# A change to a kernel

A Trainium2 kernel in Tile for eight cores. Each change is traced through the code before it is run; then its result is given, and at the end why.

## The inputs

From the reference program:

~~~python
D_MODEL = 2048
BATCH = 1
SEQ = 256
DEPTH = 1
CHUNK = 64
Q_BLOCK = 128
N_MEM = 256
EPS = 1e-6
ROPE_THETA = 500000.0
FOX_HEADS = 8
FOX_DIM = 128
FOX_W = FOX_HEADS * FOX_DIM
DIFF_HEADS = 4
DIFF_QK_DIM = 64
DIFF_V_DIM = 2 * DIFF_QK_DIM
DIFF_QK_W = DIFF_HEADS * 2 * DIFF_QK_DIM
DIFF_V_W = DIFF_HEADS * DIFF_V_DIM
ROPE_DIM = DIFF_QK_DIM // 4
MEM_HEADS = 4
MEM_DIM = 128
MEM_W = MEM_HEADS * MEM_DIM
D_FF = 5632
IN_SIZES = (FOX_W, FOX_W, FOX_W, FOX_HEADS, DIFF_QK_W, DIFF_QK_W, DIFF_V_W, MEM_W)
D_IN = sum(IN_SIZES)
kernel_name = 'hybrid_gated_fox_diffattn_macaron_block'
_drawn_inputs = setup_float32
def setup_float32(seed: int = 0) -> dict:
    key = jax.random.key(0)
    ks = iter(jax.random.split(key, 48))
    L = DEPTH
    def nrm(shape, fan_in):
        return jax.random.normal(next(ks), shape, jnp.float32) * fan_in ** -0.5
    def gain(n):
        return 1.0 + 0.05 * jax.random.normal(next(ks), (L, n), jnp.float32)
    return {
        'x': jax.random.normal(next(ks), (BATCH, SEQ, D_MODEL), jnp.float32),
        'mem': jax.random.normal(next(ks), (BATCH, N_MEM, D_MODEL), jnp.float32),
        'ffn1_pre_g': gain(D_MODEL),
        'ffn1_w_gate': nrm((L, D_MODEL, D_FF), D_MODEL),
        'ffn1_w_up': nrm((L, D_MODEL, D_FF), D_MODEL),
        'ffn1_w_down': nrm((L, D_FF, D_MODEL), D_FF),
        'ffn1_post_g': gain(D_MODEL),
        'mix_pre_g': gain(D_MODEL),
        'w_in': nrm((L, D_MODEL, D_IN), D_MODEL),
        'fox_f_bias': jax.random.uniform(next(ks), (L, FOX_HEADS), jnp.float32, 1.0, 4.0),
        'diff_lambda_q1': 0.1 * jax.random.normal(next(ks), (L, DIFF_QK_DIM), jnp.float32),
        'diff_lambda_k1': 0.1 * jax.random.normal(next(ks), (L, DIFF_QK_DIM), jnp.float32),
        'diff_lambda_q2': 0.1 * jax.random.normal(next(ks), (L, DIFF_QK_DIM), jnp.float32),
        'diff_lambda_k2': 0.1 * jax.random.normal(next(ks), (L, DIFF_QK_DIM), jnp.float32),
        'diff_head_g': gain(DIFF_V_DIM),
        'mem_norm_g': gain(D_MODEL),
        'w_mem_kv': nrm((L, D_MODEL, 2 * MEM_W), D_MODEL),
        'w_branch_fox': nrm((L, FOX_W, D_MODEL), FOX_W),
        'w_branch_diff': nrm((L, DIFF_V_W, D_MODEL), DIFF_V_W),
        'w_branch_mem': nrm((L, MEM_W, D_MODEL), MEM_W),
        'w_merge_gate': nrm((L, D_MODEL, 3 * D_MODEL), D_MODEL),
        'b_merge_gate': 0.02 * jax.random.normal(next(ks), (L, 3 * D_MODEL), jnp.float32),
        'w_out': nrm((L, D_MODEL, D_MODEL), D_MODEL),
        'mix_post_g': gain(D_MODEL),
        'ffn2_pre_g': gain(D_MODEL),
        'ffn2_w_gate': nrm((L, D_MODEL, D_FF), D_MODEL),
        'ffn2_w_up': nrm((L, D_MODEL, D_FF), D_MODEL),
        'ffn2_w_down': nrm((L, D_FF, D_MODEL), D_FF),
        'ffn2_post_g': gain(D_MODEL),
    }
def setup_float32(seed=0):
    import zlib
    import numpy as np
    out = dict(_drawn_inputs(seed))
    spreads = {}
    factors = {'diff_lambda_q1': 200.0,
     'mem_norm_g': 8.0,
     'b_merge_gate': 8.0,
     'ffn2_post_g': 3.466,
     'diff_lambda_q2': 64.0,
     'diff_lambda_k2': 64.0,
     'diff_head_g': 8.0,
     'fox_f_bias': 3.739}
    for name, (base, spread) in spreads.items():
        noise = np.random.default_rng([zlib.crc32(name.encode()), seed]).standard_normal(out[name].shape)
        drawn = base * np.exp(spread * noise) if base else spread * noise
        out[name] = __import__('jax').numpy.asarray(drawn.astype(out[name].dtype))
    for name, factor in factors.items():
        out[name] = (out[name] * factor).astype(out[name].dtype)
    return out
def setup_inputs():
    return {k: jnp.asarray(v).astype(jnp.bfloat16) for k, v in setup_float32(0).items()}
~~~

## The kernel

This version passes the check below.

~~~python
import numpy as np
import ml_dtypes
from concourse import mybir
import concourse.bass as bass
BF = mybir.dt.bfloat16
F32 = mybir.dt.float32
AF = mybir.ActivationFunctionType
ALU = mybir.AluOpType
AX = mybir.AxisListType
CORES = ("core_a", "core_b", "hbm")
GROUPS = [list(range(8))]
EPS = 1e-6
NEG = -1e30
P = 128
J = 16
FL = 704
def input_shard_spec():
    col = (None, None, CORES)
    row = (None, CORES, None)
    return {
        "ffn1_w_gate": col,
        "ffn1_w_up": col,
        "ffn1_w_down": row,
        "ffn2_w_gate": col,
        "ffn2_w_up": col,
        "ffn2_w_down": row,
        "w_mem_kv": col,
        "w_branch_fox": col,
        "w_branch_diff": col,
        "w_branch_mem": col,
        "w_out": row,
    }
def _tables():
    bf = ml_dtypes.bfloat16
    p = np.arange(P)
    ident = np.eye(P)
    rot = np.zeros((P, P))
    for blk in (0, 64):
        for d in range(8):
            rot[blk + d + 8, blk + d] = -1.0
            rot[blk + d, blk + d + 8] = 1.0
    ones = np.ones((P, P))
    causal = np.where(p[None, :] <= p[:, None], 0.0, NEG)
    sel = (p[:, None] % 16 == np.arange(16)[None, :]).astype(float)
    upper = np.where(p[:, None] <= p[None, :], 1.0, 0.0)
    same_t = (p[:, None] // 8 == p[None, :] // 8) / 2048.0
    cb = np.concatenate([ident, rot, ones, sel, upper, same_t], axis=1).astype(bf)
    pos = np.arange(256, dtype=np.float32)
    inv = (np.float32(500000.0) ** (-np.arange(0, 16, 2, dtype=np.float32) / np.float32(16))).astype(np.float32)
    ang = (pos[:, None] * inv[None, :]).astype(np.float32)
    cos, sin = np.cos(ang).T, np.sin(ang).T
    scal = np.zeros((8, P, 24), np.float32)
    cs = np.zeros((8, P, 2, 256), np.float32)
    um = np.zeros((8, P, 3, P), np.float32)
    for r in range(8):
        cs[r, :, 0] = 1.0
        if r < 4:
            scal[r, :, 0] = 128.0**-0.5
            scal[r, :, 3] = 1.0
            scal[r, :, 8 + 2 * r] = 1.0
            scal[r, :, 16 + 2 * r + 1] = 1.0
            um[r, :, 0] = causal
            um[r, :, 1] = causal
            um[r, :, 2] = NEG
        else:
            for blk in (0, 64):
                for off in (0, 8):
                    cs[r, blk + off : blk + off + 8, 0] = cos
                    cs[r, blk + off : blk + off + 8, 1] = sin
            scal[r, :64, 0] = 64.0**-0.5
            scal[r, 64:, 1] = 64.0**-0.5
            scal[r, :, 2] = 1.0
            scal[r, :, 4] = 0.8
            scal[r, :, 5] = -0.5
            um[r, :, 0] = np.where(p[None, :] // 64 <= p[:, None] // 64, 0.0, NEG)
    return dict(
        cb=cb,
        scal=scal.reshape(8 * P, 24),
        cs=cs.reshape(8 * P, 512),
        um=um.reshape(8 * P, 384).astype(bf),
    )
class Interleaver:
    def __init__(self, free_banks):
        self.t = 0.0
        self.events = {}
        self.tasks = []
        self.free_banks = free_banks
    def add(self, gen, prio):
        self.tasks.append([gen, 0.0, None, prio])
    def fire(self, name, delay=0.0):
        self.events[name] = self.t + delay
    def run(self):
        while self.tasks:
            best = None
            for task in self.tasks:
                gen, ready, cond, prio = task
                if cond is not None:
                    if cond[0] == "ev":
                        if cond[1] not in self.events:
                            continue
                        ready = max(ready, self.events[cond[1]])
                    elif len(self.free_banks) < cond[1]:
                        continue
                key = (0, prio) if ready <= self.t else (1, ready)
                if best is None or key < best[0]:
                    best = (key, ready, task)
            assert best is not None, "no task can run"
            _, ready, task = best
            self.t = max(self.t, ready)
            task[2] = None
            try:
                kind, val = next(task[0]); print("IL", round(self.t), task[0].__name__, task[3], kind, val, len(self.free_banks))
            except StopIteration:
                self.tasks.remove(task)
                continue
            if kind == "pe":
                self.t += val
                task[1] = self.t
            elif kind == "wait":
                task[1] = self.t + val
            elif kind == "until":
                task[1] = val
            elif kind == "prio":
                task[3] = val
            else:
                task[1] = self.t
                task[2] = (kind, val)
def kernel(tc, ins, outs):
    engines = {mybir.EngineType.PE, mybir.EngineType.Activation, mybir.EngineType.DVE, mybir.EngineType.SP}
    with tc.sbuf_pool(name="sb", bufs=1) as pool, tc.psum_pool(name="ps", bufs=1) as pp:
        with tc.sbuf_pool(name="wp", bufs=1) as wp:
            with tc.manual_schedule(engines=engines):
                _body(tc, ins, outs, pool, pp, wp)
def _body(tc, ins, outs, pool, pp, wp):
    nc = tc.nc
    out = outs[0]
    tabs = {k: nc.inline_tensor(v, name=f"tab_{k}") for k, v in _tables().items()}
    sp = nc.sync
    gq = nc.gpsimd
    mm = nc.tensor.matmul
    COL = 0.515
    free_banks = list(range(8))
    il = Interleaver(free_banks)
    held = {}
    def bank(shape, name, dt=F32):
        assert free_banks, "no free PSUM bank for " + name
        i = free_banks.pop(0)
        cnt[0] += 1
        t = pp.tile(shape, dt, name=f"{name}_{cnt[0]}", tag=f"b{i}")
        held[id(t)] = (i, t)
        return t
    def free(t):
        free_banks.append(held.pop(id(t))[0])
    cnt = [0]
    def sb(shape, dt, name, tag=None, bufs=None):
        cnt[0] += 1
        n = f"{name}_{cnt[0]}"
        return pool.tile(shape, dt, name=n, tag=tag or n, bufs=bufs)
    def big(name, tag):
        return sb([P, 4096], BF, name, tag=tag)
    def mid(shape, name):
        return sb(shape, BF, name, tag="mid", bufs=3)
    def wt(shape, dt, name, offset):
        cnt[0] += 1
        return wp.tile(shape, dt, name=f"{name}_{cnt[0]}", offset=offset)
    YB = 8 * 4 * FL * 2
    DB = 2 * YB
    table = [None]
    def need(name):
        if table[0] != name:
            nc.scalar.preload_act_table_set(name)
            table[0] = name
    NLE, SILU = "natural_log_exp_and_others", "silu_and_others"
    def act(dst, src, func, **kw):
        if func in (AF.Exp, AF.Ln):
            need(NLE)
        elif func == AF.Silu:
            need(SILU)
        return nc.scalar.activation(dst, src, func, **kw)
    V = nc.vector
    loads = []
    DEPTH = 4
    def load(dst, src, depth=None):
        d = sp.dma_start(out=dst, in_=src)
        loads.append(d)
        if depth and len(loads) > depth:
            tc.add_manual_dep(
                d.ins,
                loads[-1 - depth].ins.name,
                mybir.DependencyInfo(mybir.DependencyClass.Sync, mybir.DependencyReason.DATA),
                reason="short queue ahead of the exchanges",
            )
        return d
    xt = big("x", "bigA")
    xv = xt[:].rearrange("p (h f) -> p h f", h=2)
    xsrc = ins["x"][0].rearrange("(h p) f -> p h f", h=2)
    def load_x(c):
        load(xv[:, :, c * 512 : c * 512 + 512], xsrc[:, :, c * 512 : c * 512 + 512])
    load_x(0)
    cbt = sb([P, 656], BF, "cb")
    grow = sb([P, P], BF, "grow")
    grow1 = sb([16, P], BF, "grow1")
    nc.scalar.dma_start(out=grow1[:], in_=ins["ffn1_pre_g"][:, :].rearrange("o (j p) -> (o j) p", p=P))
    nc.scalar.dma_start(out=cbt[:], in_=tabs["cb"][:, :])
    need(NLE)
    warm = sb([P, 512], BF, "warm", tag="xch", bufs=4)
    V.memset(warm[:], 0.0)
    epst = sb([P, 1], F32, "eps")
    V.memset(epst[:], EPS)
    mean2048 = sb([P, P], BF, "mean2048")
    V.memset(mean2048[:], 1.0 / 2048)
    mean128 = sb([P, P], BF, "mean128")
    V.memset(mean128[:], 1.0 / 128)
    onesf = sb([P, P], F32, "onesf")
    V.memset(onesf[:], 1.0)
    gains = ["ffn1_post_g", "mix_pre_g", "mix_post_g", "ffn2_pre_g"]
    for i, g in enumerate(gains):
        gq.dma_start(out=grow[i * 16 : i * 16 + 16, :], in_=ins[g][:, :].rearrange("o (j p) -> (o j) p", p=P))
    gq.dma_start(out=grow[70:71, :], in_=ins["diff_head_g"][:, :])
    gpid = gq.partition_id()
    bm = ins["b_merge_gate"][0, :].rearrange("(i r m p) -> i r m p", i=3, r=8, m=2)
    for i in range(3):
        gq.dma_start(out=grow[64 + 2 * i : 66 + 2 * i, :], in_=bm[i, bass.ds(gpid, 1), :, :].rearrange("a m p -> (a m) p"))
    scal = sb([P, 24], F32, "scal")
    gq.dma_start(out=scal[:], in_=tabs["scal"][bass.ds(gpid * P, P), :])
    xo = wt([32, 2048], BF, "xo", YB + 28928)
    for h in range(2):
        gq.dma_start(out=xo[h * 16 : h * 16 + 16, :], in_=ins["x"][0, bass.ds(gpid * 16 + h * 128, 16), :])
    sil = sb([P, 2, 6, P], BF, "sil")
    gmem_b = sb([P, 16], BF, "gmemb")
    gq.dma_start(out=gmem_b[:], in_=ins["mem_norm_g"][0, :].rearrange("(p j) -> p j", j=16))
    fb8 = sb([P, 8], BF, "fb8")
    gq.dma_start(out=fb8[:], in_=ins["fox_f_bias"][0:1, :].to_broadcast([P, 8]))
    lamv = sb([1, 4, 64], BF, "lamv")
    for i, n in enumerate(["diff_lambda_q1", "diff_lambda_k1", "diff_lambda_q2", "diff_lambda_k2"]):
        gq.dma_start(out=lamv[:, i, :], in_=ins[n][:, :])
    def load_gu(wg, wu, base, order, tiles, depth=None, before=None):
        gv = ins[wg][0].rearrange("(j p) f -> p j f", p=P)
        uv = ins[wu][0].rearrange("(j p) f -> p j f", p=P)
        for c in order:
            if before:
                before(c)
            t = wt([P, 2, 2 * FL], BF, f"{wg}{c}", base + c * 8 * FL)
            for q in (0, 1) if c == 0 and not depth else (slice(0, 2),):
                load(t[:, q, 0:FL], gv[:, 2 * c : 2 * c + 2, :][:, q, :], depth)
                load(t[:, q, FL:], uv[:, 2 * c : 2 * c + 2, :][:, q, :], depth)
            tiles[c] = t
    def load_down(wn, tiles, depth=None):
        for n in range(4):
            t = wt([P, 6, 512], BF, f"{wn}{n}", DB + n * 6144)
            cols = slice(n * 512, n * 512 + 512)
            load(t[64:128, 0, :], ins[wn][0, 0:64, cols], depth)
            wv = ins[wn][0, 64:704, cols].rearrange("(u p) f -> p u f", p=P)
            for u in (0, 2, 4) if depth else (0,):
                n_u = min(2, 5 - u) if depth else 5
                load(t[:, 1 + u : 1 + u + n_u, :], wv[:, u : u + n_u, :], depth)
            tiles[n] = t
    gu1, wd1 = [None] * 8, [None] * 4
    memh = []
    def before_gu1(c):
        if c in (2, 4, 5):
            load_x({2: 1, 4: 2, 5: 3}[c])
        if c == 5:
            for h in range(2):
                t = wt([P, 2048], BF, "mem", YB + 33024 + h * 4096)
                load(t[:], ins["mem"][0, h * 128 : h * 128 + 128, :])
                memh.append(t[:])
    load_gu("ffn1_w_gate", "ffn1_w_up", 0, range(8), gu1, before=before_gu1)
    wkv = wt([P, J, P], BF, "wkv", YB + 24832)
    load(wkv[:], ins["w_mem_kv"][0].rearrange("(p j) f -> p j f", j=J))
    load_down("ffn1_w_down", wd1)
    pid = sp.partition_id()
    two = sp.snap(pid >= 4)
    base = sp.snap(pid * 128 + ((pid >= 1) + (pid >= 2) + (pid >= 3)) * 128)
    win = wt([P, J, 6 * P + 8], BF, "win", YB)
    wiv = ins["w_in"][0].rearrange("(j p) f -> p j f", p=P)
    def load_win(slot, n, off):
        for j in range(0, 16, 4):
            load(win[:, j : j + 4, slot * P : slot * P + n], wiv[:, j : j + 4, bass.ds(off, n)], DEPTH)
    load_win(0, P, base + two * 2184)
    load_win(2, 256, base + two * 1672 + 1024)
    load_win(4, 256, base + two * 1160 + 2048)
    load(win[:, :, 6 * P : 6 * P + 8], wiv[:, :, 3072:3080], 3)
    load_win(1, P, base + two * 3592 + 128)
    cst = sb([P, 2, 256], F32, "cs")
    load(cst[:], tabs["cs"][bass.ds(pid * P, P), :].rearrange("p (a t) -> p a t", a=2), 3)
    umt = sb([P, 3, P], BF, "um")
    load(umt[:], tabs["um"][bass.ds(pid * P, P), :].rearrange("p (a t) -> p a t", a=3), 3)
    wgv = ins["w_merge_gate"][0].rearrange("(j p) (i f) -> p j i f", p=P, i=3)
    wgate = []
    for i in range(3):
        t = wt([P, J, 256], BF, f"wgate{i}", i * 8192)
        for j in range(0, 16, 4):
            load(t[:, j : j + 4, :], wgv[:, j : j + 4, i, bass.ds(pid * 256, 256)], 3)
        wgate.append(t)
    wbr = wt([P, 16, 256], BF, "wbr", 24576)
    wfv = ins["w_branch_fox"][0].rearrange("(k p) f -> p k f", p=P)
    load(wbr[:, 0:4, :], wfv[:, 0:4, :], DEPTH)
    load(wbr[:, 4:8, :], wfv[:, 4:8, :], DEPTH)
    load(wbr[:, 8:12, :], ins["w_branch_diff"][0].rearrange("(k p) f -> p k f", p=P), DEPTH)
    load(wbr[:, 12:16, :], ins["w_branch_mem"][0].rearrange("(k p) f -> p k f", p=P), DEPTH)
    wo = wt([P, 2, 2048], BF, "wo", 32768)
    for k in range(2):
        for n in (0, 1024):
            load(wo[:, k, n : n + 1024], ins["w_out"][0, k * P : k * P + P, n : n + 1024], DEPTH)
    selc = wt([P, 8, P], BF, "selc", 40960)
    gfin_b = wt([P, 256], BF, "gfinb", 43008)
    gsrc = ins["ffn2_post_g"][0, :].rearrange("(c d) -> c d", c=8)
    load(gfin_b[:], gsrc.unsqueeze(0).to_broadcast([16, 8, 256]), DEPTH)
    gu2, wd2 = [None] * 8, [None] * 4
    ident, rotm, ones, sel = cbt[:, 0:128], cbt[:, 128:256], cbt[:, 256:384], cbt[:, 384:400]
    upper = sb([P, P], F32, "upper")
    identf = sb([P, P], F32, "identf")
    same_t = sb([P, P], F32, "samet")
    nc.gpsimd.tensor_copy(upper[:], cbt[:, 400:528])
    nc.gpsimd.tensor_copy(same_t[:], cbt[:, 528:656])
    nc.gpsimd.tensor_copy(identf[:], ident)
    upper, identf, same_t = upper[:], identf[:], same_t[:]
    wps = bank([P, 512], "warm")
    for _ in range(6):
        mm(wps[:], lhsT=warm[:, 0:128], rhs=warm[:], start=True, stop=True)
    free(wps)
    def rstd_into(dst, src):
        act(dst, src, AF.Ln, bias=epst[:])
        act(dst, dst, AF.Exp, scale=-0.5)
    def transpose_step(src, diags, gain, dst, j2, blk):
        ps = bank([P, 2, 256], "tp")
        for q in range(2):
            for h in range(2):
                mm(ps[:, q, h * 128 : h * 128 + 128], lhsT=blk(src[h], j2 * 2 + q), rhs=diags[h][:, 0:P], start=True, stop=True)
        for q in range(2):
            j = j2 * 2 + q
            if q == 0:
                act(dst[:, j, :], ps[:, q, :], AF.Copy, scale=gain[:, j : j + 1])
            else:
                V.tensor_scalar(dst[:, j, :], ps[:, q, :], gain[:, j : j + 1], None, op0=ALU.mult)
        free(ps)
    def gu_lhs(gu, j, m):
        w = gu[j // 2][:, j % 2, :]
        o = 640 if m == 10 else (m % 2) * 768 + (m // 2) * P
        return w[:, o : o + P]
    h1 = big("h1", "bigB")
    h1v = h1[:].rearrange("p (j t) -> p j t", j=J)
    gps = bank([P, 1024], "gps", BF)
    nc.tensor.transpose(gps[:, 0:16], grow1[:], ident[0:16, 0:16])
    g1T = sb([P, 16], F32, "g1T")
    V.tensor_copy(g1T[:], gps[:, 0:16])
    free(gps)
    xs_ = [xv[:, 0, :], xv[:, 1, :]]
    idents = [cbt, cbt]
    ag_s = sb([P, 1], F32, "ags")
    fbs = sb([P, 8], F32, "fbs")
    xss = sb([P, 2, 4], F32, "xss")
    xjk = mid([P, 2048], "xjunk")
    rbc = sb([P, 256], F32, "rbc", tag="yg", bufs=1)
    def x_step(j2):
        transpose_step(xs_, idents, g1T, h1v, j2, lambda s, j: s[:, j * P : j * P + P])
        if j2 % 2 == 1:
            c = j2 // 2
            cols = slice(c * 512, c * 512 + 512)
            act(xjk[:, 0:512], xs_[0][:, cols], AF.Square, accum_out=xss[:, 0, c : c + 1])
            V.scalar_tensor_tensor(xjk[:, 1024:1536], xs_[1][:, cols], 1.0, xs_[1][:, cols], op0=ALU.mult, op1=ALU.mult, accum_out=xss[:, 1, c : c + 1])
    def scale_diag(sums, dg):
        xr = sb([P, 2], F32, "xrs")
        V.tensor_reduce(xr[:], sums[:], axis=AX.X, op=ALU.add)
        V.tensor_scalar(xr[:], xr[:], 1.0 / 2048, None, op0=ALU.mult)
        rstd_into(xr[:], xr[:])
        for h in range(2):
            V.tensor_scalar(dg[:, h, :], ident, xr[:, h : h + 1], None, op0=ALU.mult)
    def scale_bcast(dst, dg):
        yield "banks", 1
        rps = bank([P, 2, P], "rbc")
        for h in range(2):
            mm(rps[:, h, :], lhsT=onesf[:], rhs=dg[:, h, :], start=True, stop=True)
        act(dst, rps[:].rearrange("p h t -> p (h t)"), AF.Copy)
        free(rps)
        yield "pe", 500
    def transpose_gains():
        gps = bank([P, 1024], "gps", BF)
        nc.tensor.transpose(gps[:, 0:71], grow[0:71, :], ident[0:71, 0:71])
        V.tensor_copy(gT[:], gps[:, 0:71])
        free(gps)
        V.scalar_tensor_tensor(ag_s[:], hg, scal[:, 4:5], scal[:, 3:4], op0=ALU.mult, op1=ALU.add)
        V.tensor_copy(fbs[:], fb8[:])
    gT = sb([P, 71], F32, "gT")
    gcol = {g: gT[:, i * 16 : i * 16 + 16] for i, g in enumerate(gains)}
    bmT = gT[:, 64:70]
    hg = gT[:, 70:71]
    xT = sb([P, 512], F32, "xT")
    def gate_up(gu, moving, order, ko, ac, sl):
        yield "banks", 3
        bk = [bank([P, 4, P], "gu2") for _ in range(3)]
        def one(m, i):
            mm(
                bk[m // 4][:, m % 4, :],
                lhsT=gu_lhs(gu, order[i], m),
                rhs=moving(order[i]),
                start=(i == 0 and m % 4 == 0),
                stop=(i == J - 1),
                skip_group_check=True,
            )
        for i in range(ko):
            for m in range(11):
                one(m, i)
            yield "pe", 11 * 128 * COL
        need(SILU)
        for b in (2, 0, 1):
            nm = min(4, 11 - 4 * b)
            for m in range(4 * b, 4 * b + nm):
                for i in range(ko, J):
                    one(m, i)
                    if i % 8 == 7:
                        yield "pe", min(8, J - ko) * 128 * COL
            v = bk[b]
            if b == 2:
                act(sl[64:128, 4, :], v[0:64, 0, :], AF.Silu)
                act(sl[0:64, 5, :], v[64:128, 0, :], AF.Silu)
                act(sl[64:128, 5, :], v[0:64, 2, :], AF.Silu)
                V.tensor_tensor(ac[:, 5, :], sl[:, 5, :], v[:, 1, :], op=ALU.mult)
            else:
                k = 2 * b
                act(sl[64:128, k : k + 2, :], v[0:64, 0:4:2, :], AF.Silu)
                act(sl[0:64, k + 1 : k + 3, :], v[64:128, 0:4:2, :], AF.Silu)
                if b == 0:
                    V.tensor_tensor(ac[64:128, 0, :], sl[64:128, 0, :], bk[2][64:128, 2, :], op=ALU.mult)
                    V.tensor_tensor(ac[:, 1, :], sl[:, 1, :], v[:, 1, :], op=ALU.mult)
                else:
                    V.tensor_tensor(ac[:, 2, :], sl[:, 2, :], bk[0][:, 3, :], op=ALU.mult)
                    V.tensor_tensor(ac[:, 3:5, :], sl[:, 3:5, :], v[:, 1:4:2, :], op=ALU.mult)
        for t in bk:
            free(t)
    gbanks = [bank([P, 2, 256], "gu") for _ in range(6)]
    KO = 12
    xdg = sb([P, 2, P], F32, "xdg", tag="xg", bufs=1)
    mdg = wt([P, 2, P], F32, "mdg", YB + 42240)
    rmem = wt([P, 256], F32, "rmem", YB + 41216)
    mss = sb([P, 2, 4], F32, "mss")
    def gu_mm(j, m, start, stop):
        mm(gbanks[m // 2][:, m % 2, :], lhsT=gu_lhs(gu1, j, m), rhs=h1v[:, j, :], start=start, stop=stop, skip_group_check=True)
    def done(gen):
        for _ in gen:
            pass
    for c in range(8):
        w = wkv[:, 2 * c : 2 * c + 2, :]
        nc.gpsimd.tensor_tensor(w, w, gmem_b[:, 2 * c : 2 * c + 2].unsqueeze(2).to_broadcast([P, 2, P]), op=ALU.mult)
    x_step(0)
    x_step(1)
    for j in range(KO):
        for m in range(11):
            gu_mm(j, m, j == 0 and m % 2 == 0, False)
        if j in (1, 3, 5, 7, 8, 9):
            x_step({1: 2, 3: 3, 5: 4, 7: 5, 8: 6, 9: 7}[j])
        if j == 9:
            scale_diag(xss, xdg)
        if j == 10:
            for c in range(4):
                cols = slice(c * 512, c * 512 + 512)
                act(xjk[:, 0:512], memh[0][:, cols], AF.Square, accum_out=mss[:, 0, c : c + 1])
                V.scalar_tensor_tensor(xjk[:, 1024:1536], memh[1][:, cols], 1.0, memh[1][:, cols], op0=ALU.mult, op1=ALU.mult, accum_out=mss[:, 1, c : c + 1])
            scale_diag(mss, mdg)
    done(scale_bcast(rbc[:], xdg))
    transpose_gains()
    need(SILU)
    act1 = sb([P, 6, 256], BF, "acts", tag="acts")
    pend = []
    sl1 = sil[:].rearrange("p a k t -> p (a k t)").rearrange("p (k t) -> p k t", k=6)
    for k in (5, 0, 1, 2, 3, 4):
        nm = 1 if k == 5 else 2
        for m in range(2 * k, 2 * k + nm):
            for j in range(KO, J):
                gu_mm(j, m, False, j == J - 1)
        gu = sb([P, 2, 256], BF, "gus", tag="xg" if k == 5 else ("t1", "t2", "gexp")[k % 3], bufs=1)
        V.tensor_tensor(gu[:, 0:nm, :], gbanks[k][:, 0:nm, :], rbc[:].unsqueeze(1).to_broadcast([P, nm, 256]), op=ALU.mult)
        free(gbanks[k])
        if k == 5:
            act(sl1[64:128, 5, :], gu[0:64, 0, :], AF.Silu)
            tail = gu
            continue
        act(sl1[64:128, k, :], gu[0:64, 0, :], AF.Silu)
        act(sl1[0:64, k + 1, :], gu[64:128, 0, :], AF.Silu)
        if pend:
            pend.pop()()
        if k == 0:
            pend.append(lambda: V.tensor_tensor(act1[64:128, 0, :], sl1[64:128, 0, :], tail[64:128, 0, :], op=ALU.mult))
        else:
            pend.append(lambda k=k, prev=prev: V.tensor_tensor(act1[:, k, :], sl1[:, k, :], prev[:, 1, :], op=ALU.mult))
        prev = gu
    pend.pop()()
    V.tensor_tensor(act1[:, 5, :], sl1[:, 5, :], prev[:, 1, :], op=ALU.mult)
    need(NLE)
    xops = bank([P, J, 32], "xo")
    for j in range(J):
        mm(xops[:, j, :], lhsT=xo[:, j * P : j * P + P], rhs=ident[0:32, 0:32], start=True, stop=True)
    act(xT[:].rearrange("p (h j t) -> p h j t", h=2, j=J), xops[:].rearrange("p j (h t) -> p h j t", h=2), AF.Copy)
    free(xops)
    def evac(ps, dst, n):
        o = n * 512
        if n == 3:
            act(dst[:, o : o + 256], ps[:, 0:256], AF.Copy)
            V.tensor_copy(dst[:, o + 256 : o + 512], ps[:, 256:512])
        elif n % 2 == 1:
            act(dst[:, o : o + 512], ps[:], AF.Copy)
        else:
            V.tensor_copy(dst[:, o : o + 512], ps[:])
        free(ps)
    def down(actv, wd, h, arrive=None):
        part = sb([P, 2048], BF, "part", tag="xch", bufs=4)
        recv = sb([P, 2048], BF, "recv", tag="xch", bufs=4)
        for n in range(4):
            if arrive:
                yield "until", arrive(n)
            yield "banks", 1
            ps = bank([P, 512], "dn")
            for k in range(6):
                p0 = 64 if k == 0 else 0
                mm(ps[:], lhsT=actv[p0:, k, :], rhs=wd[n][p0:, k, :], start=(k == 0), stop=(k == 5))
                if k == 2:
                    yield "pe", 3 * 512 * COL
            evac(ps, part, n)
            if n == 3:
                all_to_all(part, recv, h)
            yield "pe", 3 * 512 * COL
        return recv
    def all_to_all(part, recv, h):
        with tc.collective(replica_groups=GROUPS, shared_outs=[recv[:]], sems=1, stream=f"a2a{h}") as cc:
            (r,) = cc.sems
            inc = 0
            for i in range(2):
                cols = slice(i * 1024, i * 1024 + 1024)
                inc += cc.remote_dma_broadcast_einops(
                    recv[:, cols], part[:, cols], remote_sem=r, rearrange="R (S p) f -> S (R p) f", sizes=dict(S=8, p=16)
                )
            cc.wait_inc(r, inc, acquire=[recv[:]])
    def all_gather(dst, src, stream):
        with tc.collective(replica_groups=GROUPS, shared_outs=[dst], sems=1, stream=stream) as cc:
            (r,) = cc.sems
            inc = cc.remote_dma_broadcast_einops(dst, src, remote_sem=r, repeat="R p f -> S p R f")
            cc.wait_inc(r, inc, acquire=[dst])
    A2A_NS, AG_NS = 4800, 4000
    def square_sum(src, name):
        sq = sb([P, 256], BF, name, tag="sq", bufs=2)
        act(sq[:], src, AF.Square)
        yield "wait", 600
        yield "banks", 1
        ps = bank([P, 512], "ms")
        for j in range(J):
            mm(ps[:, 0:16], lhsT=mean2048[:], rhs=sq[:, j * 16 : j * 16 + 16], start=(j == 0), stop=(j == J - 1))
        r = sb([P, 16], F32, "rstd", tag="rstd", bufs=4)
        rstd_into(r[:], ps[:, 0:16])
        free(ps)
        yield "pe", 250
        return r
    def bc_j(r):
        return r[:].unsqueeze(1).to_broadcast([P, 16, 16])
    def bc_t(g):
        return g.unsqueeze(2).to_broadcast([P, 16, 16])
    def jt(ap):
        return ap.rearrange("p (j t) -> p j t", j=16)
    def post_norm(recv, xres, gpost, gpre, factor, name):
        yield "banks", 2
        ps = bank([P, 512], "rs")
        for j in range(J):
            mm(ps[:, j * 16 : j * 16 + 16], lhsT=recv[:, j * P : j * P + P], rhs=sel, start=True, stop=True)
        yield "pe", 250
        y = ps[:, 0:256]
        yg = sb([P, 256], F32, "yg", tag="yg", bufs=1)
        V.scalar_tensor_tensor(jt(yg[:]), jt(y), factor, bc_t(gpost), op0=ALU.mult, op1=ALU.mult)
        r = yield from square_sum(y, "sqa")
        free(ps)
        xn = sb([P, 256], F32, name, tag=name, bufs=1)
        V.tensor_tensor(jt(yg[:]), jt(yg[:]), bc_j(r), op=ALU.mult)
        V.tensor_tensor(xn[:], yg[:], xres, op=ALU.add)
        yield "wait", 1300
        xg = sb([P, 256], F32, "xg", tag="xg", bufs=1)
        V.tensor_tensor(jt(xg[:]), jt(xn[:]), bc_t(gpre), op=ALU.mult)
        r2 = yield from square_sum(xn[:], "sqb")
        hb = sb([P, 256], BF, "hb", tag="hb", bufs=2)
        V.tensor_tensor(jt(hb[:]), jt(xg[:]), bc_j(r2), op=ALU.mult)
        return xn, hb
    hmix = big("hmix", "bigB")
    hmv = hmix[:].rearrange("p (h r j t) -> p h r j t", h=2, r=8, j=16)
    kmem = sb([P, 256], BF, "kmemb")
    vmem = sb([P, 2, P], BF, "vmemb")
    a_s, b_s = scal[:, 2:3], scal[:, 3:4]
    lsc = sb([P, 4], F32, "lsc")
    def memory():
        mT = big("mT", "bigA")
        mTv = mT[:].rearrange("p (j t) -> p j t", j=J)
        for j2 in range(8):
            yield "banks", 1
            ps = bank([P, 2, 256], "tp")
            for q in range(2):
                for h in range(2):
                    blk = memh[h].rearrange("t (p j) -> t j p", j=J)[:, 2 * j2 + q, :]
                    mm(ps[:, q, h * P : h * P + P], lhsT=blk, rhs=ident, start=True, stop=True)
            if j2 % 2 == 0:
                act(mTv[:, 2 * j2 : 2 * j2 + 2, :], ps[:], AF.Copy)
            else:
                V.tensor_copy(mTv[:, 2 * j2 : 2 * j2 + 2, :], ps[:])
            free(ps)
            yield "pe", 4 * 128 * COL
            yield "wait", 200
        yield from scale_bcast(rmem[:], mdg)
        yield "wait", 500
        yield "banks", 1
        kps = bank([P, 512], "kmem")
        for j in range(J):
            mm(kps[:, 0:256], lhsT=wkv[:, j, :], rhs=mTv[:, j, :], start=(j == 0), stop=(j == J - 1))
            if j % 4 == 3:
                yield "pe", 4 * 256 * COL
        mine = sb([P, 256], BF, "kvmine", tag="hb", bufs=2)
        V.tensor_tensor(mine[:], kps[:, 0:256], rmem[:], op=ALU.mult)
        free(kps)
        yield "prio", URGENT + 0.5
        yield "ev", "hsent0"
        every = mid([P, 8, 256], "kvall")
        all_gather(every[:], mine[:], "m")
        lw = sb([1, 2, 64], F32, "lw")
        V.tensor_tensor(lw[:], lamv[:, 0:4:2, :], lamv[:, 1:4:2, :], op=ALU.mult)
        ls = sb([1, 2], F32, "ls")
        V.tensor_reduce(ls[:], lw[:], axis=AX.X, op=ALU.add)
        act(ls[:], ls[:], AF.Exp)
        lam1 = sb([1, 1], F32, "lam1")
        V.scalar_tensor_tensor(lam1[:], ls[:, 0:1], 0.2, ls[:, 1:2], op0=ALU.add, op1=ALU.subtract)
        yield "wait", 1500
        yield "banks", 1
        lps = bank([P, 512], "lam")
        mm(lps[:, 0:1], lhsT=onesf[0:1, :], rhs=lam1[:], start=True, stop=True)
        lam = sb([P, 1], F32, "lam")
        V.tensor_scalar(lam[:], lps[:, 0:1], a_s, None, op0=ALU.mult)
        free(lps)
        V.scalar_tensor_tensor(lsc[:, 3:4], lam[:], -1.0, lam[:], op0=ALU.mult, op1=ALU.max)
        V.tensor_scalar(lsc[:, 3:4], lsc[:, 3:4], 1.0, None, op0=ALU.max)
        V.reciprocal(lsc[:, 0:1], lsc[:, 3:4])
        V.scalar_tensor_tensor(lsc[:, 1:2], lam[:], -1.0, lsc[:, 0:1], op0=ALU.mult, op1=ALU.mult)
        V.scalar_tensor_tensor(lsc[:, 2:3], lsc[:, 0:1], EPS, lsc[:, 0:1], op0=ALU.mult, op1=ALU.mult)
        yield "wait", AG_NS
        vpid = V.partition_id()
        head = V.snap(vpid % 4)
        V.tensor_scalar(kmem[:], every[:, bass.ds(head, 1), :].rearrange("p o k -> p (o k)"), a_s, None, op0=ALU.mult)
        vt = sb([P, 256], BF, "vt", tag="vt")
        V.tensor_scalar(vt[:], every[:, bass.ds(head + 4, 1), :].rearrange("p o k -> p (o k)"), a_s, None, op0=ALU.mult)
        yield "wait", 500
        yield "banks", 1
        vps = bank([P, 8, P], "vt", BF)
        for h in range(2):
            nc.tensor.transpose(vps[:, h, :], vt[:, h * P : h * P + P], ident)
        V.tensor_copy(vmem[:], vps[:, 0:2, :])
        free(vps)
        il.fire("mem")
    k0 = sb([P, 256], BF, "k0")
    k1 = sb([P, 256], BF, "k1")
    v0 = sb([P, 2, P], BF, "v0")
    v1 = sb([P, 2, P], BF, "v1")
    lfb = [None, None]
    FS = 128.0**-0.5
    def project(h):
        if h == 1:
            yield "ev", "mem"
        hv = hmv[:, h]
        hc = mid([P, J, P], "hc")
        V.tensor_copy(hc[:].rearrange("p j (r t) -> p r j t", r=8), hv)
        yield "banks", 4
        ps0 = bank([P, 2, P], "qk0")
        ps1 = bank([P, 2, P], "qk1")
        vps = bank([P, 512], "v")
        rps = bank([P, 512], "rot")
        def qk(ps, m, slot):
            for j in range(J):
                mm(ps[:, m, :], lhsT=win[:, j, slot * P : slot * P + P], rhs=hv[:, :, j, :], start=(j == 0), stop=(j == J - 1))
                if j % 8 == 7:
                    yield "pe", 8 * 128 * COL
        yield from qk(ps0, 0, 0)
        yield from qk(ps0, 1, 2)
        raw = sb([P, 2, P], BF, "raw", tag="raw", bufs=2)
        act(raw[:], ps0[:], AF.Copy)
        cb_ = cst[:, 0, h * P : h * P + P].unsqueeze(1).to_broadcast([P, 2, P])
        sb_ = cst[:, 1, h * P : h * P + P].unsqueeze(1).to_broadcast([P, 2, P])
        t1 = sb([P, 2, P], F32, "t1", tag="t1", bufs=1)
        t2 = sb([P, 2, P], F32, "t2", tag="t2", bufs=1)
        V.tensor_tensor(t1[:], ps0[:], cb_, op=ALU.mult)
        for j in range(J):
            mm(vps[:, 0:264], lhsT=hc[:, j, :], rhs=win[:, j, 4 * P : 6 * P + 8], start=(j == 0), stop=(j == J - 1))
            if j % 4 == 3:
                yield "pe", 4 * 264 * COL
        mm(rps[:, 0:256], lhsT=rotm, rhs=raw[:].rearrange("p a t -> p (a t)"), start=True, stop=True)
        yield "pe", 256 * COL
        z8 = sb([P, 8], F32, "z8", tag="z8", bufs=2)
        V.tensor_tensor(z8[:], vps[:, 256:264], fbs[:], op=ALU.add)
        z = sb([P, 8], F32, "z", tag="z", bufs=2)
        V.scalar_tensor_tensor(z[:, 0:8], z8[:], -1.0, z8[:], op0=ALU.mult, op1=ALU.max)
        act(z[:, 0:8], z[:, 0:8], AF.Exp, scale=-1.0)
        act(z[:, 0:8], z[:, 0:8], AF.Ln, bias=1.0)
        act(v0[:, h, :], vps[:, 0:128], AF.Copy)
        V.tensor_tensor(t2[:], rps[:, 0:256].rearrange("p (a t) -> p a t", a=2), sb_, op=ALU.mult)
        free(rps)
        V.tensor_tensor(t1[:], t1[:], t2[:], op=ALU.add)
        qu = sb([P, 2, P], BF, "qu", tag="qu", bufs=2)
        for m in range(2):
            V.tensor_scalar(qu[:, m, :], t1[:, 0, :], scal[:, m : m + 1], None, op0=ALU.mult)
        V.tensor_copy(k0[:, h * P : h * P + P], t1[:, 1, :])
        V.scalar_tensor_tensor(z[:], z8[:], 0.0, z[:], op0=ALU.min, op1=ALU.subtract)
        zz = sb([P, 2, 8], F32, "zz", tag="zz", bufs=2)
        V.tensor_tensor(zz[:], scal[:, 8:24].rearrange("p (s f) -> p s f", s=2), z[:].unsqueeze(1).to_broadcast([P, 2, 8]), op=ALU.mult)
        zr = sb([P, 2], F32, "zr", tag="zr", bufs=2)
        V.tensor_reduce(zr[:], zz[:], axis=AX.X, op=ALU.add, negate=True)
        lf = sb([P, 2, P], F32, f"lf{h}")
        for sl in range(2):
            V.tensor_scalar(lf[:, sl, :], onesf[:], zr[:, sl : sl + 1], None, op0=ALU.mult)
        lfb[h] = lf
        yield from qk(ps1, 0, 1)
        yield from qk(ps1, 1, 3)
        q1 = sb([P, P], BF, "q1", tag="q1", bufs=2)
        act(q1[:], ps1[:, 0, :], AF.Copy, scale=FS)
        free(ps0)
        yield "ev", "mem"
        V.scalar_tensor_tensor(k1[:, h * P : h * P + P], ps1[:, 1, :], b_s, kmem[:, h * P : h * P + P], op0=ALU.mult, op1=ALU.add)
        V.scalar_tensor_tensor(v1[:, h, :], vps[:, 128:256], b_s, vmem[:, h, :], op0=ALU.mult, op1=ALU.add)
        free(ps1)
        free(vps)
        if h == 1:
            il.fire("projected")
        yield "wait", 1000
        return q1, qu
    def softmax(ps, nk, nm):
        mx = sb([P, 1], F32, "mx", tag="mx" + nm, bufs=2)
        V.tensor_reduce(mx[:], ps, axis=AX.X, op=ALU.max, negate=True)
        pr = sb([P, 256], BF, "pr", tag="pr" + nm, bufs=2)
        rs = sb([P, 2], F32, "rs", tag="rs" + nm, bufs=2)
        act(pr[:, 0:nk], ps, AF.Exp, bias=mx[:], accum_out=rs[:, 0:1])
        return pr, rs
    def diag(rs, scalar, nm):
        V.reciprocal(rs[:, 1:2], rs[:, 0:1])
        dg = sb([P, P], BF, "dga", tag="dga" + nm, bufs=2)
        if scalar is None:
            V.tensor_scalar(dg[:], ident, rs[:, 1:2], None, op0=ALU.mult)
        else:
            V.tensor_scalar(dg[:], ident, rs[:, 1:2], scalar, op0=ALU.mult, op1=ALU.mult)
        return dg
    def attend(h, q1, qu):
        y = sb([P, 2, P], BF, "y", tag="ymine", bufs=2)
        nk = P * (h + 1)
        kw = dict(skip_group_check=True)
        def forget(ps, slot):
            if h == 1:
                mm(ps[:, 0:P], lhsT=lfb[0][:, slot, :], rhs=upper, start=False, stop=False, **kw)
                mm(ps[:, P:256], lhsT=lfb[0][:, slot, :], rhs=onesf[:], start=False, stop=False, **kw)
            mm(ps[:, nk - P : nk], lhsT=lfb[h][:, slot, :], rhs=upper, start=False, stop=True, **kw)
        yield "banks", 2
        ups = bank([P, 2, 256], "ul")
        for m in range(2):
            mm(ups[:, m, 0:nk], lhsT=qu[:, m, :], rhs=k0[:, 0:nk], start=(m == 0), stop=False, **kw)
            mm(ups[:, m, nk - P : nk], lhsT=ident, rhs=umt[:, 0, :], start=False, stop=(m == 1), **kw)
        forget(ups[:, 0, :], 0)
        fps = bank([P, 512], "fl")
        if h == 0:
            mm(fps[:, 0:P], lhsT=q1[:], rhs=k1[:, 0:P], start=True, stop=False, **kw)
            mm(fps[:, P:256], lhsT=q1[:], rhs=kmem[:, P:256], start=False, stop=False, **kw)
            mm(fps[:, 0:256], lhsT=ident, rhs=umt[:, 1:3, :].rearrange("p a t -> p (a t)"), start=False, stop=False, **kw)
        else:
            mm(fps[:, 0:256], lhsT=q1[:], rhs=k1[:], start=True, stop=False, **kw)
            mm(fps[:, P:256], lhsT=ident, rhs=umt[:, 1, :], start=False, stop=False, **kw)
        forget(fps, 1)
        yield "pe", 1024 * COL + 900
        u0, r0 = softmax(ups[:, 0, 0:nk], nk, "u0")
        u1, r1 = softmax(ups[:, 1, 0:nk], nk, "u1")
        fp, rf = softmax(fps[:, 0:256], 256, "f")
        d0 = diag(r0, lsc[:, 0:1], "u0")
        d1 = diag(r1, lsc[:, 1:2], "u1")
        df = diag(rf, None, "f")
        free(ups)
        free(fps)
        yield "wait", 2400
        yield "banks", 2
        pt = bank([P, 2, P], "pt")
        for b in range(h + 1):
            mm(pt[:, b, :], lhsT=u0[:, b * P : b * P + P], rhs=d0[:], start=True, stop=False)
            mm(pt[:, b, :], lhsT=u1[:, b * P : b * P + P], rhs=d1[:], start=False, stop=True)
        pu = sb([P, 2, P], BF, "pu", tag="pu", bufs=2)
        V.tensor_copy(pu[:, 0 : h + 1, :], pt[:, 0 : h + 1, :])
        free(pt)
        ptf = bank([P, 2, P], "ptf")
        for b in range(2):
            mm(ptf[:, b, :], lhsT=fp[:, b * P : b * P + P], rhs=df[:], start=True, stop=True)
        pf = sb([P, 2, P], BF, "pf", tag="pf", bufs=2)
        act(pf[:], ptf[:], AF.Copy)
        free(ptf)
        yield "pe", 6 * 128 * COL
        yield "wait", 600
        yield "banks", 2
        yps = bank([P, P], "y")
        for b in range(h + 1):
            mm(yps[:], lhsT=v0[:, b, :], rhs=pu[:, b, :], start=(b == 0), stop=(b == h))
        yfps = bank([P, P], "yf")
        for b in range(2):
            vv = vmem[:, 1, :] if (h == 0 and b == 1) else v1[:, b, :]
            mm(yfps[:], lhsT=vv, rhs=pf[:, b, :], start=(b == 0), stop=(b == 1))
        yield "pe", 4 * 128 * COL
        sq = sb([P, P], BF, "squ", tag="squ", bufs=2)
        act(sq[:], yps[:], AF.Square)
        V.tensor_copy(y[:, 1, :], yfps[:])
        free(yfps)
        yield "wait", 700
        yield "banks", 1
        msp = bank([P, 512], "msu")
        mm(msp[:, 0:P], lhsT=mean128[:], rhs=sq[:], start=True, stop=True)
        rr = sb([P, P], F32, "rr", tag="rr", bufs=1)
        act(rr[:], msp[:, 0:P], AF.Ln, bias=lsc[:, 2:3])
        act(rr[:], rr[:], AF.Exp, scale=scal[:, 5:6])
        free(msp)
        V.scalar_tensor_tensor(y[:, 0, :], yps[:], ag_s[:], rr[:], op0=ALU.mult, op1=ALU.mult)
        free(yps)
        yall = mid([P, 8, 256], "yall")
        all_gather(yall[:], y[:].rearrange("p a t -> p (a t)"), f"ag{h}")
        if h == 0:
            il.fire("sent0")
        yield "wait", 1500 + AG_NS
        return yall
    gate_out = [[None, None], [None, None]]
    def gates(h):
        hv = hmv[:, h]
        yield "ev", f"hmix{h}"
        raw = []
        for m in range(2):
            yield "banks", 2
            ps = bank([P, 3, P], "gt")
            for i in range(3):
                for j in range(J):
                    mm(ps[:, i, :], lhsT=wgate[i][:, j, m * P : m * P + P], rhs=hv[:, :, j, :], start=(j == 0), stop=(j == J - 1))
                    if j % 8 == 7:
                        yield "pe", 8 * 128 * COL
            raw.append(ps)
        yield "ev", f"sent{h}"
        for m in range(2):
            e = sb([P, 3, P], F32, "gexp", tag="gexp", bufs=1)
            for i in range(3):
                V.tensor_scalar(e[:, i, :], raw[m][:, i, :], bmT[:, 2 * i + m : 2 * i + m + 1], -43.0, op0=ALU.add, op1=ALU.max)
            free(raw[m])
            act(e[:], e[:], AF.Exp, scale=-1.0)
            act(e[:], e[:], AF.Ln, bias=1.0)
            g = sb([P, 3, P], BF, "gate", tag="gate", bufs=4)
            act(g[:], e[:], AF.Exp, scale=-1.0)
            gate_out[h][m] = g
        il.fire(f"gates{h}")
    def merge(h, yall):
        mg = sb([P, 2, P], BF, "mg", tag="mg", bufs=2)
        for m in range(2):
            yield "banks", 2
            ps = bank([P, 3, P], "br")
            for i, (f, n) in enumerate([(0, 8), (8, 4), (12, 4)]):
                for k in range(n):
                    r, sl = (k // 2, k % 2) if i == 0 else (4 + k, i - 1)
                    mm(ps[:, i, :], lhsT=wbr[:, f + k, m * P : m * P + P], rhs=yall[:, r, sl * P : sl * P + P], start=(k == 0), stop=(k == n - 1))
                yield "pe", n * 128 * COL
            pr = sb([P, 3, P], F32, "mprod", tag="gexp", bufs=1)
            V.tensor_tensor(pr[:], ps[:], gate_out[h][m][:], op=ALU.mult)
            free(ps)
            V.tensor_tensor(pr[:, 0, :], pr[:, 0, :], pr[:, 1, :], op=ALU.add)
            V.tensor_tensor(mg[:, m, :], pr[:, 0, :], pr[:, 2, :], op=ALU.add)
        yield "wait", 1200
        part = sb([P, 2048], BF, "pmix", tag="xch", bufs=4)
        recv = sb([P, 2048], BF, "rmix", tag="xch", bufs=4)
        for n in range(4):
            yield "banks", 1
            ps = bank([P, 512], "wo")
            for m in range(2):
                mm(ps[:], lhsT=mg[:, m, :], rhs=wo[:, m, n * 512 : n * 512 + 512], start=(m == 0), stop=(m == 1))
            evac(ps, part, n)
            if n == 3:
                all_to_all(part, recv, h)
            yield "pe", 1024 * COL
        return recv
    gfin = wt([P, 256], F32, "gfin", 43520)
    URGENT, BULK = 0, 10
    def half(h):
        yield "prio", BULK + h
        yield "wait", 1300
        rc = yield from down(act1[:, :, h * P : h * P + P], wd1, h)
        yield "prio", URGENT + h
        yield "wait", A2A_NS
        x1, hb = yield from post_norm(rc, xT[:, h * 256 : h * 256 + 256], gcol["ffn1_post_g"], gcol["mix_pre_g"], 0.5, f"x1{h}")
        all_gather(hmix[:, h * 2048 : h * 2048 + 2048].rearrange("p (r f) -> p r f", r=8), hb[:], f"ag{h}")
        il.fire(f"hmix{h}", 1000 + AG_NS)
        il.fire(f"hsent{h}")
        yield "wait", 1000 + AG_NS
        yield "prio", URGENT + 4 + h
        q = yield from project(h)
        yield "prio", URGENT + h
        yall = yield from attend(h, *q)
        yield "ev", f"gates{h}"
        rc = yield from merge(h, yall)
        yield "wait", A2A_NS
        x2, hb = yield from post_norm(rc, x1[:], gcol["mix_post_g"], gcol["ffn2_pre_g"], 1.0, f"x2{h}")
        if h == 0:
            h2s.append(big("h2", "bigA"))
        h2 = h2s[0]
        all_gather(h2[:, h * 2048 : h * 2048 + 2048].rearrange("p (r f) -> p r f", r=8), hb[:], f"ag{h}")
        if h == 0:
            il.fire("sent1")
        xs = sb([P, 2, 16, 8], F32, "xs", tag="xs", bufs=1)
        act(xs[:], x2[:].rearrange("p (c b t) -> p b t c", c=8, b=2), AF.Copy)
        if h == 0:
            V.tensor_scalar(gfin[:], gfin_b[:], 0.5, None, op0=ALU.mult)
            nc.gpsimd.memset(selc[:], 0.0)
            for c in range(8):
                nc.gpsimd.tensor_copy(selc[:, c, :].rearrange("p (t k) -> p t k", k=8)[:, :, c], sel)
        yield "wait", 1000
        yield "banks", 1
        ps = bank([P, 2, P], "xr")
        for b in range(2):
            nc.tensor.transpose(ps[:, b, :], xs[:, b].rearrange("p t c -> p (t c)"), identf)
        xr = sb([P, 256], F32, "xr", tag=f"x1{h}", bufs=1)
        act(xr[:], ps[:].rearrange("p b d -> p (b d)"), AF.Copy)
        free(ps)
        yield "pe", 430
        yield "wait", AG_NS
        yield "prio", BULK + h
        hv = h2[:].rearrange("p (h r j t) -> p h r j t", h=2, r=8, j=16)[:, h]
        order = [2 * c + q for c in range(7, -1, -1) for q in range(2)]
        yield from gate_up(gu2, lambda j: hv[:, :, j, :], order, 12 if h == 0 else 0, act2[:, h], sil[:, h])
        need(NLE)
        yield "wait", 900
        rc = yield from down(act2[:, h], wd2, h)
        yield "prio", URGENT + 2 + h
        yield "wait", A2A_NS
        yield "banks", 2
        ps = bank([P, 512], "fin")
        for c in range(8):
            mm(ps[:, 0:256], lhsT=selc[:, c, :], rhs=rc[:, c * 256 : c * 256 + 256], start=(c == 0), stop=(c == 7))
        yield "pe", 2048 * COL
        jk = sb([P, 256], BF, "jk2", tag="sq", bufs=2)
        ss = sb([P, 1], F32, "ssf", tag="ssf", bufs=2)
        act(jk[:], ps[:, 0:256], AF.Square, accum_out=ss[:])
        yg = sb([P, 256], F32, "ygf", tag="yg", bufs=1)
        V.tensor_tensor(yg[:], ps[:, 0:256], gfin[:], op=ALU.mult)
        free(ps)
        yield "wait", 700
        sps = bank([P, 512], "sst")
        mm(sps[:, 0:1], lhsT=same_t, rhs=ss[:], start=True, stop=True)
        yield "pe", 300
        r = sb([P, 1], F32, "rf", tag="rf", bufs=2)
        rstd_into(r[:], sps[:, 0:1])
        free(sps)
        ob = sb([P, 256], BF, "ob", tag="hb", bufs=2)
        V.scalar_tensor_tensor(ob[:], yg[:], r[:], xr[:], op0=ALU.mult, op1=ALU.add)
        fin = mid([P, 8, 256], "finall")
        all_gather(fin[:], ob[:], f"ag{h}")
        sp.dma_start(
            out=out[0, h * 128 : h * 128 + 128, :].rearrange("(r t) (c d) -> (t c) r d", r=8, c=8),
            in_=fin[:],
        )
    def ffn2_loads():
        yield "ev", "mem"
        load_gu("ffn2_w_gate", "ffn2_w_up", YB, range(7, 5, -1), gu2, 3)
        load_down("ffn2_w_down", wd2, DEPTH)
        yield "ev", "projected"
        load_gu("ffn2_w_gate", "ffn2_w_up", YB, range(5, -1, -1), gu2, 3)
    h2s = []
    act2 = sb([P, 2, 6, P], BF, "act2", tag="acts")
    il.add(ffn2_loads(), -1)
    il.add(half(0), 0)
    il.add(half(1), 1)
    il.add(memory(), BULK + 0.5)
    il.add(gates(0), URGENT + 4.5)
    il.add(gates(1), BULK + 3)
    il.run()
~~~

## The check

Each version is built for the chip and then run in the instruction-level simulator with its race detector on. The run must end, and the outputs must be finite and agree with the reference within bounds. A version can fail by a data race, a semaphore race, a deadlock, NaN or inf, wrong values, a read of memory that it has not written, or a refusal by the build. The simulator fills memory that was never written with NaN and refuses most reads of bytes that still belong to an earlier tile. Tile gives a tile its slot at its first write; tiles of one tag take their slots in the order in which the code first writes them, while other ready work may be reordered; a deadlock over slots is found when the kernel is built.

## Change 1, to the kernel above

~~~diff
--- before.py
+++ after.py
@@ -223,6 +223,7 @@
         gq.dma_start(out=grow[64 + 2 * i : 66 + 2 * i, :], in_=bm[i, bass.ds(gpid, 1), :, :].rearrange("a m p -> (a m) p"))
     scal = sb([P, 24], F32, "scal")
     gq.dma_start(out=scal[:], in_=tabs["scal"][bass.ds(gpid * P, P), :])
+    xjk = wt([P, 1024], BF, "xjunk", YB)
     xo = wt([32, 2048], BF, "xo", YB + 28928)
     for h in range(2):
         gq.dma_start(out=xo[h * 16 : h * 16 + 16, :], in_=ins["x"][0, bass.ds(gpid * 16 + h * 128, 16), :])
@@ -351,7 +352,6 @@
     ag_s = sb([P, 1], F32, "ags")
     fbs = sb([P, 8], F32, "fbs")
     xss = sb([P, 2, 4], F32, "xss")
-    xjk = mid([P, 2048], "xjunk")
     rbc = sb([P, 256], F32, "rbc", tag="yg", bufs=1)
     def x_step(j2):
         transpose_step(xs_, idents, g1T, h1v, j2, lambda s, j: s[:, j * P : j * P + P])
@@ -359,7 +359,7 @@
             c = j2 // 2
             cols = slice(c * 512, c * 512 + 512)
             act(xjk[:, 0:512], xs_[0][:, cols], AF.Square, accum_out=xss[:, 0, c : c + 1])
-            V.scalar_tensor_tensor(xjk[:, 1024:1536], xs_[1][:, cols], 1.0, xs_[1][:, cols], op0=ALU.mult, op1=ALU.mult, accum_out=xss[:, 1, c : c + 1])
+            V.scalar_tensor_tensor(xjk[:, 512:1024], xs_[1][:, cols], 1.0, xs_[1][:, cols], op0=ALU.mult, op1=ALU.mult, accum_out=xss[:, 1, c : c + 1])
     def scale_diag(sums, dg):
         xr = sb([P, 2], F32, "xrs")
         V.tensor_reduce(xr[:], sums[:], axis=AX.X, op=ALU.add)
@@ -456,7 +456,7 @@
             for c in range(4):
                 cols = slice(c * 512, c * 512 + 512)
                 act(xjk[:, 0:512], memh[0][:, cols], AF.Square, accum_out=mss[:, 0, c : c + 1])
-                V.scalar_tensor_tensor(xjk[:, 1024:1536], memh[1][:, cols], 1.0, memh[1][:, cols], op0=ALU.mult, op1=ALU.mult, accum_out=mss[:, 1, c : c + 1])
+                V.scalar_tensor_tensor(xjk[:, 512:1024], memh[1][:, cols], 1.0, memh[1][:, cols], op0=ALU.mult, op1=ALU.mult, accum_out=mss[:, 1, c : c + 1])
             scale_diag(mss, mdg)
     done(scale_bcast(rbc[:], xdg))
     transpose_gains()
@@ -961,6 +961,6 @@
     il.add(half(0), 0)
     il.add(half(1), 1)
     il.add(memory(), BULK + 0.5)
-    il.add(gates(0), URGENT + 4.5)
+    il.add(gates(0), BULK + 2)
     il.add(gates(1), BULK + 3)
     il.run()
~~~

### Trace

1. Hunks in order.
 - Hunk 1 adds `xjk = wt([P, 1024], BF, "xjunk", YB)` before `xo`: pool `wp`, 2048 bytes per partition at byte offset YB.
 - Hunk 2 removes `xjk = mid([P, 2048], "xjunk")`: one fewer tile on tag `mid` (bufs=3).
 - Hunks 3 and 4 move the Vector junk output from columns 1024:1536 to 512:1024, in `x_step` and at j == 10.
 - Hunk 5 gives `gates(0)` priority 12 instead of 4.5.

2. Shapes. The ACT output `xjk[:, 0:512]` and the Vector output `xjk[:, 512:1024]` are each 512 wide, as are the inputs `cols`. The last column is 1023 of 1024. The halves share no byte and nothing reads them; only `xss` and `mss` matter. Both engines may write SBUF. Closed.

3. Which bytes does the new tile cover? YB = 8·4·704·2 = 45056. `gu1` chunk 7 covers 39424 to 45056, so it ends where `xjk` begins. `xjk` covers 45056 to 47104. `win = wt([P, J, 6 * P + 8], BF, "win", YB)` is 16·776·2 = 24832 bytes, 45056 to 69888. So all of `xjk` lies inside `win`. `wkv`, `xo`, `mem`, `rmem` and `mdg` begin at YB+24832 or above and are clear of it.

4. Which of `win` and `xjk` owns the bytes first? The `wt` call for `xjk` comes earlier, but a tile takes its slot at its first write. First writes as the code issues them: `load_win(0, P, base + two * 2184)` on SP comes in the load section. The first write of `xjk` is the ACT Square in `x_step(1)`, well below, after `h1`, `g1T` and the warm matmuls. The early call therefore does not reserve the bytes.

5. Could the first `win` load still be kept back behind `xjk`? Its target bytes are free, because nothing has written YB before it. Ahead of it on SP are the x, `gu1`, `mem`, `wkv` and `wd1` loads, all into unused bytes. Its own dependency, from `load(..., DEPTH)`, names the load four places earlier in `loads`, a transfer among the `wd1` loads, so no compute precedes it. That dependency delays its execution, which could let an allocator working in simulated time serve `xjk` first. Nothing printed makes `win` depend on `xjk`. In written order `win` takes the bytes.

6. With `win` as owner, when are the bytes released? Release depends on all accessors. The readers are in `project`: `mm(ps[:, m, :], lhsT=win[:, j, ...` and `rhs=win[:, j, 4 * P : 6 * P + 8]`, for h = 0 and h = 1. So the ACT Square of `x_step(1)` must wait for `project(1)`.

7. Can `project(1)` run while that Square waits? `kernel` puts PE, Activation, DVE and SP under `manual_schedule`, keeping their written order. On ACT, everything after the first Square stands behind it: the Copy evacuations of `x_step(2)`, then `rstd_into` for `xdg`, then the Silu of `act1`. `x_step(2)`, called at j = 1, must have its q = 0 half copied by ACT into `h1v`. At j = 4 `gu_mm` reads that block on PE. PE stops there, and `half`, whose `down` reads `act1`, is never reached. `hmix` is never gathered, so `project` never reads `win`. The cycle is: Square, release of `win`, `project` matmuls, `act1`, `h1v`, Square.

8. Is the overlap harmless in the opposite allocation? There the `win` loads wait for the last junk write at j = 10. The loads that point needs (x, `gu1` chunks 0 to 5, `mem`) precede `win` on SP, so that order would finish. The later `gu2` chunk 0 at YB waits for `projected` anyway. The result therefore turns on step 4's order.

9. Tag `mid` without the junk tile: `hc` of half 0, `kvall` and `hc` of half 1 come first. `hc` of half 1 follows event `mem`, fired after the `kvall` reads. Each `yall` follows the reads of its half's `hc`, and `fin` follows `merge`. Three slots suffice.

10. Does `gates(0)` at priority 12 starve anything? It can run whenever other tasks wait, and needs only `hmix0`, banks and `sent0`. `merge(0)` waits for `gates0`. Banks at the worst: while waiting for `mem`, `project(0)` holds 3 after `free(ps0)`. The two gate tasks hold at most 4, which leaves 1 for `memory`. Once `mem` fires, `project(1)` may take 4 but finishes without asking for more. `gate` has four slots for four tiles, and each `gexp` tile is consumed without a yield. Closed.

11. Weighing. Shapes, `mid` and bank counts close. What remains is the overlap of `xjk` with `win`: its first write follows that of `win` in the code, while the reads of `win` need work queued behind that write. The expected failure is a slot cycle found at build. The residual doubt is an allocator that serves explicit offsets by call order or by simulated time, under which the kernel would finish. Forecast: deadlock.

Verdict before the run: it deadlocks (chance of passing: 36 in 100).

### Result

The version deadlocked.

~~~text
concourse.bass_interp.DeadlockException: Deadlock detected!
Tile hmix_85_611 (needed by I-835, InstRemoteDMABroadcastHostgenTriggerAnt from kernel.py::535) is waiting for a slot of tag 'bigB' of pool 'sb' (bufs=1); all of that tag's slots are held by h1_46_261.
Tile selc_40_245 (needed by I-1727, InstMemset from kernel.py::904) is waiting for a slot of tag 'offset=40960 bytes=2048 bufs=1 align_bytes=32' of pool 'wp' (bufs=1); live tiles on the bytes of that tag's free slots: ffn1_w_gate7_26_179.
Tile xjunk_11_135 (needed by I-304, InstActivation from kernel.py::179) is waiting for a slot of tag 'offset=45056 bytes=2048 bufs=1 align_bytes=32' of pool 'wp' (bufs=1); live tiles on the bytes of that tag's free slots: win_32_198.
Tile wgate1_36_225 (needed by I-226, InstDMACopy from kernel.py::184) is waiting for a slot of tag 'offset=8192 bytes=8192 bufs=1 align_bytes=32' of pool 'wp' (bufs=1); live tiles on the bytes of that tag's free slots: ffn1_w_gate2_19_158.
If the tiles on a line above must be live at the same time, raise bufs= for their tag or give some of them another tag.
If tiles on the same bytes must be live at the same time, give one of them other bytes, for example with offset= or a larger ring window.
Core 0, ins I-227, InstDMACopy from kernel.py::184 deadlocked waiting for instruction I-226, InstDMACopy from kernel.py::184 to start in instruction I-227
Core 0, ins I-228, InstDMACopy from kernel.py::184 deadlocked waiting for instruction I-227, InstDMACopy from kernel.py::184 to start in instruction I-228
Core 0, ins I-233, InstDMACopy from kernel.py::184 deadlocked waiting for instruction I-232, InstDMACopy from concourse/kernel
~~~

## Trying a fix

Steps 4 to 7 found it: `xjunk_11_135`, needed by I-304 at `offset=45056`, waits for `win_32_198`. A repair can supply 2048 bytes free from `x_step(1)` to j == 10. YB+43008 to YB+45056 meets only `mdg` and `gu2` chunk 7, both first written later.

~~~diff
--- before.py
+++ after.py
@@ -224,5 +224,5 @@
     scal = sb([P, 24], F32, "scal")
     gq.dma_start(out=scal[:], in_=tabs["scal"][bass.ds(gpid * P, P), :])
-    xjk = wt([P, 1024], BF, "xjunk", YB)
+    xjk = wt([P, 1024], BF, "xjunk", YB + 43008)
     xo = wt([32, 2048], BF, "xo", YB + 28928)
     for h in range(2):
~~~

`mdg` overlaps the junk by 256 bytes, but `scale_diag(mss, mdg)` first writes it after the last junk writes, so that wait points backwards. `gu2` chunk 7 comes after event `mem`. `win` and `memh` are clear, and the range ends at DB, so the pool does not grow. The bank schedule was already built. A second fault from the changed `mid` rotation or the later `gates(0)` could have been hidden, but seems unlikely. Chance of passing: 88 in 100.

The patched version passed the check.

The run confirms that the junk tile passes the check at `YB + 43008`, and that `gates(0)` at priority 12 and tag `mid` without the junk tile pass with it; no run tested either hunk alone, and the patched version was not run on a chip. The patch cures the fault. It adds only a backward wait of `mdg` and `gu2` chunk 7, and gives up no part of the change.

## Why change 1 failed

The deciding rule, from the printed check, is that a tile gets its slot at its first write, not at the `wt` call; of overlapping tiles placed by offset, the first writes keep program order, each waiting for the last use of the tiles written earlier on its bytes. In the original kernel the scratch came from tag `mid`, sharing no bytes with `win`.

On a chip. The build stops while the instructions are being ordered, so no program exists and nothing reaches a chip.

The trace in hindsight. Steps 4, 6 and 7 decided it: first-write order, the readers that hold `win`, and the cycle through ACT. The doubt in steps 5 and 11 about an allocator using call order or simulated time is settled: first writes on overlapping bytes keep program order, so `win` was served first. The patched version leaves those bytes to `win`.

Step 10 is false in "`project(0)` holds 3 after `free(ps0)`" and "leaves 1 for `memory`". `rps` is freed earlier as well, so only `ps1` and `vps` remain, 2 banks; with 4 for the gate tasks, 2 are left. Its conclusion stands.

To carry over. When scratch is placed by offset on bytes that another tile also uses, compare the first writes of the two tiles, not their `wt` calls. Then check whether the uses that release the first owner depend on work queued behind the second tile's first write.
